# A change to a kernel

A Trainium2 kernel in Tile. Each change is traced through the code before it is run; then its result is given, and at the end why.

## The inputs

From the reference program:

~~~python
D_MODEL = 1024
BATCH = 1
SEQ = 256
DEPTH = 2
N_EVEN = (DEPTH + 1) // 2
N_ODD = DEPTH // 2
EPS = 1e-6
GLA_HEADS = 4
GLA_DK = 64
GLA_DV = 128
GLA_RANK = 16
GLA_TAU = 16.0
GLA_CHUNK = 64
GLA_QK = GLA_HEADS * GLA_DK
GLA_V = GLA_HEADS * GLA_DV
SWA_HEADS = 8
SWA_KV_HEADS = 2
SWA_HEAD_DIM = 64
SWA_GROUP = SWA_HEADS // SWA_KV_HEADS
WINDOW = 128
SWA_BLOCK = 128
SWA_Q = SWA_HEADS * SWA_HEAD_DIM
SWA_KV = SWA_KV_HEADS * SWA_HEAD_DIM
N_BUCKETS = 32
MAX_DISTANCE = 128
IN_SPLITS = (GLA_QK, GLA_QK, GLA_V, GLA_V, GLA_RANK, SWA_Q, SWA_KV, SWA_KV)
IN_COLS = GLA_QK + GLA_QK + GLA_V + GLA_V + GLA_RANK + SWA_Q + SWA_KV + SWA_KV
MIX_OUT = GLA_V + SWA_Q
POOL_WINDOWS = (2, 4, 8, 16)
POOL_GROUP = D_MODEL // 4
D_FF = 4 * D_MODEL
DEPTH_2 = 1
PLE_DIM = 256
MOBA_HEADS = 8
MOBA_HEAD_DIM = D_MODEL // 16
MOBA_WIDTH = MOBA_HEADS * MOBA_HEAD_DIM
MOBA_BLOCK = 256
MOBA_TOPK = 3
MOBA_Q_CHUNK = 64
RET_HEADS = 4
RET_HEAD_DIM = D_MODEL // 8
RET_CHUNK = 256
def setup_inputs(seed=0):
    out = dict(first_inputs(seed))
    for name, value in second_inputs(seed + 1).items():
        if name != "x":
            out[name + "_2"] = value
    return out
def setup_inputs(seed=0):
    import zlib
    import numpy as np
    out = dict(_drawn_inputs(seed))
    spreads = {}
    factors = {'gla_b_gate': 6.075,
     'gla_norm_w': 5.666,
     'attn_sinks': 8.0,
     'attn_norm_2': 3.161,
     'ret_norm_2': 7.448,
     'ffn_norm_2': 11.904,
     'conv_b_2': 31.371,
     'ple_norm_2': 200.0,
     'final_norm_2': 23.822,
     'p_2': 8.0,
     'w_ple_2': 8.0,
     'w_ple_gate_2': 8.0}
    for name, (base, spread) in spreads.items():
        noise = np.random.default_rng([zlib.crc32(name.encode()), seed]).standard_normal(out[name].shape)
        drawn = base * np.exp(spread * noise) if base else spread * noise
        out[name] = __import__('jax').numpy.asarray(drawn.astype(out[name].dtype))
    for name, factor in factors.items():
        out[name] = (out[name] * factor).astype(out[name].dtype)
    return out
~~~

## The kernel

This version passes the check below. Parts that the changes do not touch are left out, as marked.

~~~python
# ... lines 1 to 4 stand in the diff
from concourse import mybir
from concourse.masks import make_identity
from concourse._compat import with_exitstack
F32 = mybir.dt.float32
F32R = mybir.dt.float32r
BF16 = mybir.dt.bfloat16
I32 = mybir.dt.int32
AF = mybir.ActivationFunctionType
ALU = mybir.AluOpType
AX = mybir.AxisListType
P = 128
S = 256
D = 1024
KC = 8
UNIT = 2048
HALF = 1024
# ... lines 21 to 26 stand in the diff
    u = k // (P * kper)
    return w.reshape(u, kper, P, n).transpose(0, 2, 1, 3).reshape(u, P, kper * n)
def bform(w, nper=2 * P):
    k, n = w.shape
    u = n // nper
    return w.reshape(k // P, P, u, nper).transpose(2, 1, 0, 3).reshape(u, P, (k // P) * nper)
def cols(v):
    return v.reshape(-1, P).T
COL = {}
def _col_layout():
    at = 0
# ... lines 38 to 46 left out
def buckets(dist):
    half = 16
# ... lines 49 to 66 left out
    sm = np.ones((P, 2 * S), np.float32)
# ... lines 68 to 77 left out
    dec = np.where(t >= 0, np.exp(log_g[None, :, None] * np.maximum(t, 0)), 0.0) * P ** -0.5
# ... lines 79 to 86 left out
def pack(inputs):
# ... lines 88 to 101 left out
    out["ada_bp"] = np.stack([a["ada_b"][1, 0][:D], a["ada_b"][1, 0][D : 2 * D]])
    cp = [cols(a["c"][0])]
    for l in range(2):
        for j in range(2):
            cp += [cols(a["norm_w"][l, j]), cols(a["ada_b"][l, j][:D]), cols(a["ada_b"][l, j][D : 2 * D])]
    cp += [cols(a["attn_norm_2"][0]), cols(a["ffn_norm_2"][0]), cols(a["ple_norm_2"][0])]
# ... lines 108 to 114 stand in the diff
        w[:, :256], w[:, 256:512], w[:, 512:1024], w[:, 1024:1536], w[:, 1536:1552], w[:, 1552:2064], w[:, 2064:2192], w[:, 2192:2320],
    )
    sqh = sq.reshape(D, 2, 4, 64).transpose(0, 2, 1, 3).reshape(D, 512)
    out["wa"] = kform(np.concatenate([gv, gg], axis=1), 2)
# ... lines 119 to 127 stand in the diff
    w = a["w_in_2"][0]
    mq, mk, mv, rq, rk, rv, rg = (w[:, i * 512 : (i + 1) * 512] for i in range(7))
    out["w_vv"] = kform(np.concatenate([mv, rv], axis=1), 2)
    out["w_qk"] = np.concatenate([bform(mq), bform(mk), bform(rq), bform(rk)], axis=0)
    out["w_rg"] = kform(rg, 4)
    out["w_out_2"] = kform(a["w_out_2"][0], 2)
# ... lines 134 to 141 left out
class Ada:
    pass
class Job:
    def __init__(self, load, parts):
        self.load, self.parts = load, list(parts)
    def fetch(self):
# ... lines 148 to 153 stand in the diff
        v = lambda t: t.rearrange("p (k n) -> p k n", k=self.per)
        self.parts = [(v(h), v(l)) for _, h, l in parts]
# ... lines 156 to 161 stand in the diff
    def __init__(self, ctx, tc, a, out):
        self.tc, self.nc, self.a, self.out = tc, tc.nc, a, out
        PS = bass.MemoryType.PSUM
        pool = lambda name, bufs=1, **k: ctx.enter_context(tc.tile_pool(name=name, bufs=bufs, **k))
        self.cp = pool("const")
        self.rawp = pool("raw", 6)
        self.wp = pool("split", 17)
        self.hp = pool("acts", 2)
        self.gp = pool("work", 14)
        self.tp = pool("small", 24)
# ... lines 172 to 178 stand in the diff
    def by_hand(self):
        return self.tc.manual_schedule(engines={mybir.EngineType.DVE, mybir.EngineType.Activation})
    def table(self, name="natural_log_exp_and_others"):
        self.tc.keep_in_program_order(self.nc.scalar.preload_act_table_set(name))
    def name(self, s):
        self.uid += 1
        return f"{s}_{self.uid}"
    def g(self, shape, name="g", dtype=F32):
        n = int(np.prod(shape[1:]))
        assert n <= (2048 if dtype == BF16 else 1024)
        t = self.gp.tile([shape[0], n], dtype, tag="g", name=self.name(name))
        if len(shape) == 2:
# ... lines 191 to 203 stand in the diff
        at, n = COL[name]
        return self.colpack[:, at : at + n] if i is None else self.colpack[:, at + i : at + i + 1]
    def row(self, tensor_ap, n, name):
        t = self.g([P, n], name) if n >= 512 else self.cp.tile([P, n], F32, name=name)
        self.dma(t, bass.AP(tensor=tensor_ap.tensor, offset=tensor_ap.offset, ap=[[0, P], [1, n]]))
        return t
    def bg(self, n=1, ahead=1):
        for _ in range(n):
            if not self.bgq:
                return
            for j in self.bgq[:ahead]:
                j.fetch()
            self.bgq[0].parts.pop(0)()
            if not self.bgq[0].parts:
                self.bgq.pop(0)
# ... lines 219 to 221 left out
    def take(self, job, ahead=1):
        while job in self.bgq:
            self.bg(1, ahead)
        return job.w
    def unit_job(self, src, k, n=UNIT):
        def load():
            job.upper, job.lower, job.w = self.unit_halves(self.fetch(src, n), k)
        def part(i):
# ... lines 230 to 235 stand in the diff
        self.nc.vector.tensor_sub(lo, src, hi.bitcast(F32))
    def fetch(self, src, n=UNIT):
        raws = [self.rawp.tile([P, HALF], F32, tag="raw", name=self.name("raw")) for _ in range(0, n, HALF)]
        for i, t in enumerate(raws):
            self.dma(t, src[:, i * HALF : i * HALF + HALF])
        return raws
    def unit_halves(self, raws, k):
        tile = lambda s: self.wp.tile([P, HALF], F32R, tag="half", name=self.name(s))
# ... lines 244 to 247 left out
    def unit(self, src, k, n=UNIT):
# ... lines 249 to 258 left out
    def aform(self, out, xT, w, tb, ks, first, last, c0=0):
        n = out.shape[-1]
        ts = slice(tb * P, tb * P + P)
        for i, (kx, kw) in enumerate(ks):
# ... lines 263 to 272 left out
        for i, (kx, kw) in enumerate(ks):
# ... lines 274 to 280 left out
    def acts(self, name="hT"):
        return (
            self.hp.tile([P, KC, S], F32R, tag="hh", name=self.name(name)),
            self.hp.tile([P, KC, S], F32R, tag="hl", name=self.name(name)),
        )
    def rsig(self, out, ms, scale, eps):
        t = self.sm(int(np.prod(out.shape[1:])), "ln")
        if len(out.shape) == 3:
            t = t.rearrange("p (a b) -> p a b", a=out.shape[1])
        self.nc.scalar.activation(t, ms, AF.Ln, bias=eps, scale=scale)
        self.nc.scalar.activation(out, t, AF.Exp, scale=-0.5)
    def squares(self, src, vector=False):
# ... lines 293 to 299 left out
    def root(self, t):
        r = self.sm(1, "r")
        self.rsig(r, t, 1.0 / D, self.eps)
        return r
    def rms(self, src, vector=False):
# ... lines 305 to 309 left out
    def chain(self, tb, xT, A, B=None, x=None, r=None, how="d"):
# ... lines 311 to 324 left out
        def turn(together=False, shared=False):
# ... lines 326 to 353 left out
    def update(self, tb, acc, G=None):
# ... lines 355 to 366 left out
        ts = [self.g([P, 512], "gy") for _ in range(2)]
# ... lines 368 to 388 left out
            def load():
                job.w = self.fetch(a["ada_ss"][l, j, kc])
# ... lines 391 to 397 left out
            def load():
                if i == 0:
                    o.acc[key] = self.ap.tile([P, D], F32, tag="acc", name=self.name("racc"))
                    nc.gpsimd.memset(o.acc[key], 0.0)
                    nc.gpsimd.dma_start(o.acc[key][0:1, :], bias)
                job.w = self.fetch(src[i])
# ... lines 404 to 435 left out
        o.acc = {}
        o.ss, o.ab = ss, ab
# ... lines 438 to 446 left out
    def finals(self, accs, xT, units, mid, end, first=True):
        ws = [u() for u, _ in units]
        while self.bgq:
            self.bg()
        for tb in range(2):
# ... lines 452 to 455 left out
    def tok_split(self, src, xT, kc0, tb, scale=None):
# ... lines 457 to 469 left out
        cp = self.cp
        self.ident = cp.tile([P, P], F32, name="ident")
# ... lines 472 to 476 left out
        self.eps = cp.tile([P, 1], F32, name="eps")
# ... lines 478 to 481 left out
        self.dma(self.crow, bass.AP(tensor=a["c"].tensor, offset=a["c"].offset, ap=[[0, P], [1, D]]))
# ... lines 483 to 485 left out
        for tb in range(2):
# ... lines 487 to 498 left out
    def scores(self, tb, q, k, bias, nsink, order, fill=0):
        nc = self.nc
        nk = P * (tb + 1)
        per = 512 // nk
        s = [self.g([P, 4, S], "sc") for _ in range(2)]
        nm = self.sm(8, "nm")
        den = self.sm(8, "den")
        for p0 in range(0, 8, per):
            hh = order[p0 : p0 + per]
# ... lines 508 to 521 left out
        if nsink is not None:
            es = self.sm(8, "es")
            nc.vector.tensor_sub(es, nm, nsink)
            nc.scalar.activation(es, es, AF.Exp)
            nc.vector.tensor_add(den, den, es)
# ... lines 527 to 538 stand in the diff
                for i in range(4):
                    nc.tensor.transpose(b[:, i], s[hg][:, i, kb * P : kb * P + P], self.ident)
                nc.scalar.copy(pT[:, kb], b)
        def products():
            o = self.bank("o").rearrange("p (h d) -> p h d", h=8)
            for p in range(8):
# ... lines 545 to 555 stand in the diff
            def load():
                job.w = [self.g([P, D], "ada") for _ in range(2)]
                for t in range(2):
                    self.dma(job.w[t], a["ada_ss"][0, 0, kc][:, t * D : t * D + D])
            job = Job(load, [lambda: None])
            return job
# ... lines 562 to 568 left out
        self.bgq = jobs
# ... lines 570 to 575 left out
        xT = self.acts("h0")
# ... lines 577 to 579 left out
        for tb in range(2):
            nc.vector.tensor_scalar_mul(xn[tb], self.x[tb], rs[tb])
        def turn(h):
            for tb in range(2):
                b = self.bank("tr")
                for i in range(4):
                    kc = 4 * h + i
                    nc.tensor.transpose(b[:, i * P : i * P + P], xn[tb][:, kc * P : kc * P + P], self.ident)
                nc.scalar.copy(xnT[h][:, :, tb * P : tb * P + P], b.rearrange("p (a b) -> p a b", a=4))
# ... lines 589 to 613 left out
        accs = self.accs()
# ... lines 615 to 623 left out
        banks = [self.bank("fm").rearrange("p (a b) -> p a b", a=2) for _ in range(4)]
        for i in range(4):
# ... lines 626 to 638 left out
            wb = weights(wbs[i], low)
# ... lines 640 to 644 left out
            if i == 2:
                o.wg = self.g([16, S], "wg")
                self.dma(o.wg, a["gla_wg"])
                o.smask = self.g([P, 512], "smask")
                self.dma(o.smask, a["smask"])
                o.cmask = self.cp.tile([P, P], I32, name="cmask")
# ... lines 651 to 864 stand in the diff
        end(accs)
    def pooling(self, ad):
        nc, a = self.nc, self.a
        o = Ada()
        pT = self.acts("pl")
        band = [self.g([P, 2, 4, P], "band"), self.g([P, 1, 4, P], "band")]
        src = a["band"].rearrange("p (b g t) -> p b g t", b=3, g=4)
# ... lines 872 to 874 left out
        def load():
            upper, lower, o.w = self.unit_halves(self.fetch(a["pool_w"]), 8)
            o.acc = self.accs()
            for f in upper:
                f()
            def rest():
                for f in lower:
                    f()
            return rest
        halves = [slice(i * 512, i * 512 + 512) for i in range(2)]
        def scaled(tb):
            h = self.g([P, D], "ht")
            ht.append(h)
            for hs in halves:
                nc.vector.tensor_mul(h[:, hs], self.x[tb][:, hs], ad.Arow[:, hs])
# ... lines 890 to 909 left out
        o.load, o.scaled, o.norm, o.pool, o.mix = load, scaled, norm, pool, mix
# ... lines 911 to 913 left out
        allk = [(k, k) for k in range(KC)]
# ... lines 915 to 926 left out
        def load():
            fetch()
            for u in range(len(srcs)):
                upper(u)
                lower(u)
        o.fetch, o.upper, o.lower = fetch, upper, lower
        def run(tb, post=None, between=None):
# ... lines 934 to 955 left out
        o.load, o.run = load, run
        return o
    def mlp(self, l, xT, en, mid, end):
        nc, a = self.nc, self.a
        allk = [(k, k) for k in range(KC)]
        E, R = self.E, self.R
# ... lines 962 to 977 left out
        accs = None
        down = lambda d: self.unit(a["w2"][l, d], 2)
        ks = [(0, 0), (1, 1)]
        for u in range(E, 16):
            post(u, first[0] if u == E else up(u))
            d = u - E
            w = down(d)
            if accs is None:
# ... lines 986 to 992 stand in the diff
    def mixer2_entry(self, xT):
        nc, a = self.nc, self.a
        o = Ada()
        def load():
            o.ws = [self.unit(a["w_vv"][u], 2) for u in range(4)]
            o.accs = self.accs()
            o.mv, o.rv = self.g([P, 2, 512], "mv"), self.g([P, 2, 512], "rv")
        def run(tb, between=None):
# ... lines 1001 to 1006 left out
        o.load, o.run = load, run
        return o
    def mixer2(self, xT, en, mid, end):
        nc, a = self.nc, self.a
        allk = [(k, k) for k in range(KC)]
        en.run(1)
        mv, rv = en.mv, en.rv
        both = self.g([P, 10, P], "alibi", BF16)
# ... lines 1015 to 1021 left out
        def project(dst, i, j, scale=1.0):
# ... lines 1023 to 1032 left out
        mT = self.acts("m2")
        half = lambda h: slice((h % 2) * 64, (h % 2) * 64 + 64)
# ... lines 1035 to 1038 left out
        order = [0, 2, 4, 6, 1, 3, 5, 7]
        def m_scores(tb):
            return self.scores(
                tb,
                lambda h, tb: mq[half(h), h // 2, tb * P : tb * P + P],
                lambda h, nk: mk[half(h), h // 2, :nk],
                alibi,
                None,
# ... lines 1047 to 1053 stand in the diff
        self.dma(dec, a["decay"].rearrange("p (h t) -> p h t", h=4))
        s0 = m_scores(0)
        project(rq, 2, 0)
        m_values(0, s0)
        s1 = m_scores(1)
# ... lines 1059 to 1064 left out
        for hg in range(2):
# ... lines 1066 to 1075 left out
        ws = [self.unit(a["w_rg"][u], 4) for u in range(2)]
        gw = self.g([P, 2, 512], "rgw")
# ... lines 1078 to 1108 left out
        accs = self.accs()
        for tb in range(2):
# ... lines 1111 to 1113 left out
    def ffn(self, xT, en, mid, end):
        nc, a = self.nc, self.a
        allk = [(k, k) for k in range(KC)]
# ... lines 1117 to 1136 left out
        E, R = 4, 4
# ... lines 1138 to 1140 left out
        accs = None
# ... lines 1142 to 1163 left out
        pT = (ph[:, 0], ph[:, 1])
        self.split(pT[0], pT[1], pr.rearrange("p (a b) -> p a b", a=2))
        out = [self.g([P, D], "ple") for _ in range(2)]
        def half(tb):
            for h in range(2):
                hs = slice(h * 512, h * 512 + 512)
                b = self.bank("ple")
                self.aform(b, pT, w, tb, [(0, 0), (1, 1)], True, True, hs.start)
                nc.scalar.copy(out[tb][:, hs], b)
        return out, half
    def run(self):
        nc, a = self.nc, self.a
        self.setup()
        ad = {(l, j): self.ada(l, j, self.r_pool if (l, j) == (1, 0) else None) for l in range(2) for j in range(2)}
        E = self.E
        def link(chain, en, fill=0):
            turn = chain(1)
            en.load()
            def between():
                turn()
                self.bg(fill, 2)
            en.run(0, between=between)
        h1 = self.acts("h1")
        e1 = self.entry([a["w1"][0, u] for u in range(E)], h1)
        def c1(tb, accs):
            self.update(tb, accs[tb], ad[0, 0].G)
            return self.chain(tb, h1, ad[0, 1].A, ad[0, 1].B, how="m")
        d = ad[1, 0]
        def end1(accs):
            fin = lambda f: Job(None, [f])
            self.bgq = (
                ad[0, 1].g_jobs()
                + d.p_jobs()
                + [fin(ad[0, 1].g_fin)]
                + d.q_jobs()
                + [fin(d.p_fin)]
                + d.g_jobs()
                + [fin(d.q_fin)]
# ... lines 1202 to 1208 stand in the diff
            pl = box["pl"] = self.pooling(d)
            with self.by_hand():
                self.update(0, accs[0], ad[0, 1].G)
                sq = self.squares(self.x[0])
                pl.scaled(0)
                r = self.root(sq)
# ... lines 1215 to 1217 left out
        def end(accs):
# ... lines 1219 to 1222 left out
            G, A, B = d.G, ad[1, 1].A, ad[1, 1].B
            with self.by_hand():
                e3.upper(0)
                mul, add = self.gated(1, accs[1], ad[0, 1].G)
# ... lines 1227 to 1268 left out
        self.bgq = ad[1, 1].g_jobs() + [Job(None, [lambda: None, ad[1, 1].g_fin])]
# ... lines 1270 to 1315 left out
                def __init__(g, tb, at, n):
                    g.tb, g.n, g.hs = tb, n, slice(at, at + n)
                    g.b = self.bank("pg")[:, :n]
                    for u in range(4):
                        self.aform(g.b, box["h6"], ws[u], tb, [(2 * u, 0), (2 * u + 1, 1)], u == 0, u == 3, at)
# ... lines 1321 to 1327 left out
                def sums(g, ss):
                    nc.scalar.activation(g.sg, self.x[g.tb][:, g.hs], AF.Square, accum_out=ss)
                def scaled(g, o):
                    x = self.x[g.tb][:, g.hs]
                    nc.vector.tensor_mul(o[:, g.hs], x, box["fin2"][:, g.hs])
# ... lines 1333 to 1394 left out
~~~

## The check

Each version is built for the chip and then run in the instruction-level simulator with its race detector on. The run must end, and the outputs must be finite and agree with the reference within bounds. A version can fail by a data race, a semaphore race, a deadlock, NaN or inf, wrong values, a read of memory that it has not written, or a refusal by the build. The simulator fills memory that was never written with NaN and refuses most reads of bytes that still belong to an earlier tile. Tile gives a tile its slot at its first write; tiles of one tag take their slots in the order in which the code first writes them, while other ready work may be reordered; a deadlock over slots is found when the kernel is built. The race detector takes semaphore waits and drains, with what follows from them, as order. Queue order serves between TensorE's matmuls and transposes, except in the row-tile case below; on another engine it does not order a compute instruction's write after an earlier compute instruction's read, whatever the distance. It also counts as data races, when nothing orders them, two engines on one PSUM bank and 32-partition quadrant, reads included; two matmuls from different row tiles of one tiling mode into one bank and quadrant; and two Pool instructions in which different Q7 cores both read or both write the same 16 partitions, the cores being counted from each operand's start partition. A wait on an engine's compute instruction covers its earlier compute instructions. Most reads of SBUF or PSUM bytes last written under another tensor's name are refused, padding included.

## Change 1, to the kernel above

~~~diff
--- before.py
+++ after.py
@@ -1,4 +1,4 @@
-from contextlib import ExitStack
+from contextlib import ExitStack, nullcontext
 import numpy as np
 import concourse.bass as bass
 import concourse.tile as tile
@@ -21,6 +21,7 @@
 EPS = 1e-6
 GN_EPS = 1e-5
 WINDOWS = (2, 4, 8, 16)
+HEADS = [0, 1, 4, 5, 2, 3, 6, 7]
 NEG = -1e30
 def kform(w, kper):
     k, n = w.shape
@@ -108,7 +109,7 @@
     cp += [cols(a["conv_w_2"][0][k]) for k in range(3)] + [cols(a["conv_b_2"][0]), cols(a["gla_b_gate"][0]), cols(a["gla_norm_w"][0])]
     out["colpack"] = np.concatenate(cp, axis=1)
     out["rowpack"] = np.concatenate(
-        [a["final_norm_w"], a["pool_scale"][0], a["final_norm_2"], a["ret_norm_2"][0], a["attn_sinks"][0], a["norm_w"][1, 0]]
+        [a["final_norm_w"], a["pool_scale"][0], a["final_norm_2"], a["ret_norm_2"][0], a["attn_sinks"][0][HEADS], a["norm_w"][1, 0]]
     )
     w = a["attn_w_in"][0]
     gq, gk, gv, gg, glr, sq, sk, sv = (
@@ -119,9 +120,11 @@
     out["wb"] = kform(np.concatenate([gq, gk, sk, sv, sqh[:, :128], glr, np.zeros((D, 112), np.float32)], axis=1), 2)
     out["wsq1"] = bform(sqh[:, 128:256], P)[0]
     out["wsq2"] = bform(sqh[:, 256:512])[0]
-    out["w_out"] = kform(a["attn_w_out"][0], 2)
+    wo = a["attn_w_out"][0]
+    wo = np.concatenate([wo[:512], wo[512:].reshape(8, 64, D)[HEADS].reshape(512, D)])
+    out["w_out"] = kform(wo, 2)
     out["gla_wg"] = a["gla_w_gate"][0]
-    out["rel_bias"] = a["rel_bias"]
+    out["rel_bias"] = a["rel_bias"][:, HEADS]
     out["pool_w"] = a["pool_w"][0].reshape(4, 2, P, 256).transpose(2, 0, 1, 3).reshape(P, UNIT)
     out["w1"] = np.stack([bform(a["mlp_w1"][l]) for l in range(2)])
     out["w2"] = np.stack([kform(a["mlp_w2"][l], 2) for l in range(2)])
@@ -148,6 +151,12 @@
         if self.load:
             self.load()
             self.load = None
+FILL = (1, 0, 1, 1, 1, 0, 4, 1, 0, 0, 2, 0, 2, 0, 2, 1, 1, 3, 0, 0, 2, 3, 2, 4, 10, 6, 0, 1, 1)
+MLP_FILL = (4, 4, 3, 4, 2, 4, 2, 4, 3, 4, 4, 5)
+LINK_FILL = 9
+AHEAD = 4
+ORDER = "gggwmgwmmmwwmmmm"
+PLAIN = (True, False)
 class Weights:
     def __init__(self, parts, k):
         self.per = k // len(parts)
@@ -156,6 +165,14 @@
     def chunk(self, k, c0, c1):
         h, l = self.parts[k // self.per]
         return h[:, k % self.per, c0:c1], l[:, k % self.per, c0:c1]
+class Sums:
+    def __init__(self, banks):
+        self.banks, self.shape = banks, (P, 512 * len(banks))
+    def __getitem__(self, at):
+        a, b, _ = at[1].indices(self.shape[1])
+        i = a // 512
+        assert b <= 512 * i + 512
+        return self.banks[i][:, a - 512 * i : b - 512 * i]
 class Net:
     E = 4
     R = 4
@@ -172,7 +189,7 @@
         self.dgp = pool("diag", 2)
         self.ap = pool("rows", 2)
         self.bgq = []
-        self.accp = pool("acc", 2, space=PS)
+        self.accp = pool("acc", 4, space=PS)
         self.wkp = pool("wk", 4, space=PS)
         self.dp = pool("dram", 1, space=bass.MemoryType.DRAM)
         self.uid = 0
@@ -191,13 +208,17 @@
             return t
         if len(shape) == 3:
             return t.rearrange("p (a b) -> p a b", a=shape[1])
+        if len(shape) == 5:
+            return t.rearrange("p (a b c d) -> p a b c d", a=shape[1], b=shape[2], c=shape[3])
         return t.rearrange("p (a b c) -> p a b c", a=shape[1], b=shape[2])
     def sm(self, n, name="s"):
         return self.tp.tile([P, 16], F32, tag="sm", name=self.name(name))[:, :n]
     def bank(self, name="bk"):
         return self.wkp.tile([P, 512], F32, tag="wk", name=self.name(name))
     def accs(self):
-        return [self.accp.tile([P, D], F32, tag="acc", name=self.name("acc")) for _ in range(2)]
+        return [Sums([self.acc_bank() for _ in range(2)]) for _ in range(2)]
+    def acc_bank(self):
+        return self.accp.tile([P, 512], F32, tag="acc", name=self.name("acc"))
     def dma(self, out, in_):
         self.nc.sync.dma_start(out, in_)
     def col(self, name, i=None):
@@ -230,6 +251,14 @@
             job.upper[i]()
             job.lower[i]()
         job = Job(load, [lambda i=i: part(i) for i in range(n // HALF)])
+        return job
+    def plain_job(self, src, k):
+        def load():
+            ts = [self.wp.tile([P, HALF], F32, tag="half", name=self.name("plain")) for _ in range(2)]
+            for i, t in enumerate(ts):
+                self.dma(t, src[:, i * HALF : i * HALF + HALF])
+            job.w = ts
+        job = Job(load, [lambda: None])
         return job
     def split(self, hi, lo, src):
         self.nc.scalar.copy(hi, src)
@@ -527,12 +556,13 @@
         rd = self.sm(8, "rd")
         nc.vector.reciprocal(rd, den)
         return s, rd
-    def values(self, tb, state, v, order):
+    def values(self, tb, state, v, order, ow):
         nc = self.nc
         s, rd = state
         pTs = []
+        both = self.g([P, 2, 1, 4, P], "pT") if tb == 0 else None
         for hg in range(2):
-            pT = self.g([P, tb + 1, 4, P], "pT")
+            pT = both[:, hg] if tb == 0 else self.g([P, 2, 4, P], "pT")
             pTs.append(pT)
             for kb in range(tb + 1):
                 b = self.bank("pt").rearrange("p (a b) -> p a b", a=4)
@@ -545,11 +575,10 @@
                 h = order[p]
                 for kb in range(tb + 1):
                     nc.tensor.matmul(o[:, h], pTs[p // 4][:, kb, p % 4], v(h, kb), start=kb == 0, stop=kb == tb)
-            ow = self.g([P, 512], "ow")
             nc.vector.tensor_mul(ow.rearrange("p (h d) -> p h d", h=8), o, rd[:, :, None].to_broadcast([P, 8, 64]))
             return ow
         return products
-    def hybrid_start(self, ad):
+    def hybrid_start(self, ad, jsq):
         nc, a = self.nc, self.a
         o = Ada()
         def ss_job(kc):
@@ -651,214 +680,330 @@
                 self.dma(o.cmask, a["cmask"])
                 o.flip = self.cp.tile([P, P], F32, name="flip")
                 self.dma(o.flip, a["flip"])
+            if i == 3:
                 o.bias = [self.g([P, 4, S], "bias") for _ in range(2)]
                 for t in range(2):
                     by_query = bass.AP(tensor=scr.tensor, offset=scr.offset + 4 * t * 384, ap=[[1, P], [384, 4], [1, S]])
                     self.dma(o.bias[t], by_query)
-            if i == 3:
-                o.gw = self.g([P, 2, 512], "gw")
-                self.table("silu_and_others")
+                o.w1 = self.take(jsq[0], 3)
+                o.gv = self.g([P, 2, 512], "gv")
                 for tb in range(2):
-                    nc.scalar.activation(o.gw[:, tb], accs[tb][:, 512:], AF.Silu)
-                self.table()
-            for f in (7, 6, 5, 4, 3, 2, 1, 0):
-                self.bform(banks[f // 2][:, f % 2], xT, wb, f * P, [(2 * i, 0), (2 * i + 1, 1)], i == 0 and f % 2 == 1, i == 3)
-                if i == 3 and f == 6:
-                    o.glr = self.cp.tile([16, S], F32, name="glr")
-                    nc.scalar.copy(o.glr, banks[3][:16, 1])
-                    o.sq = self.g([P, 4, S], "sq")
-                    nc.scalar.activation(o.sq[:, 0], banks[3][:, 0], AF.Copy, scale=0.125)
-                if i == 3 and f == 4:
-                    for t in range(2):
-                        nc.tensor.matmul(banks[3][:, t], o.wg[:, t * P : t * P + P], o.glr, start=True, stop=True)
+                    nc.vector.tensor_copy(o.gv[:, tb], accs[tb][:, :512])
+                o.w2 = self.take(jsq[1], 3)
+            with self.tc.manual_schedule(engines={mybir.EngineType.PE}) if i == 3 else nullcontext():
+                for f in (7, 6, 5, 4, 3, 2, 1, 0):
+                    self.bform(banks[f // 2][:, f % 2], xT, wb, f * P, [(2 * i, 0), (2 * i + 1, 1)], i == 0 and f % 2 == 1, i == 3)
+                    if i == 3 and f == 6:
+                        o.glr = self.cp.tile([16, S], F32, name="glr")
+                        nc.scalar.copy(o.glr, banks[3][:16, 1])
+                        o.sq = self.g([P, 4, S], "sq")
+                        nc.scalar.activation(o.sq[:, 0], banks[3][:, 0], AF.Copy, scale=0.125)
+                    if i == 3 and f == 4:
+                        for t in range(2):
+                            nc.tensor.matmul(banks[3][:, t], o.wg[:, t * P : t * P + P], o.glr, start=True, stop=True)
         nc.vector.tensor_scalar_mul(o.sink, o.sink, -1.0)
         o.xT, o.accs, o.banks = xT, accs, banks
         return o
     def hybrid(self, ad, nxt, mid, end):
         nc, a = self.nc, self.a
         jsq = [self.unit_job(a["wsq1"], KC, 1024), self.unit_job(a["wsq2"], KC)]
-        jwo = [self.unit_job(a["w_out"][u], 2) for u in range(4)]
+        jwo = [(self.plain_job if PLAIN[u // 2] else self.unit_job)(a["w_out"][u], 2) for u in range(4)]
         g, m = ad.g_jobs(), nxt.s_jobs()
-        self.bgq = jsq + g[:2] + jwo[:2] + g[2:] + jwo[2:] + m
+        its = {"g": iter(g), "w": iter(jwo), "m": iter(m)}
+        self.bgq = jsq + [next(its[c]) for c in ORDER]
         with self.tc.manual_schedule(engines={mybir.EngineType.DVE, mybir.EngineType.Activation, mybir.EngineType.SP}):
-            o = self.hybrid_start(ad)
-        xT, accs0, banks = o.xT, o.accs, o.banks
-        wg, smask, cmask, sink, flip, bias = o.wg, o.smask, o.cmask, o.sink, o.flip, o.bias
-        allk = [(k, k) for k in range(KC)]
-        sq, lg = o.sq, banks[3]
-        gw = o.gw
-        gv = self.g([P, 2, 512], "gv")
-        skT = self.g([P, 2, S], "skv")
-        az = self.g([P, 2, S], "az")
-        la = self.g([P, 2, S], "la")
-        cs = self.g([P, 2 * S], "cs")
-        k_sb = self.g([P, 2, S], "gk")
-        q_sb = self.g([P, 2, S], "gq")
-        e1, e2, e3f = (self.g([P, 2 * S], f"e{i}") for i in (1, 2, 3))
-        flat = lambda t: t.rearrange("p a b -> p (a b)")
-        chunks = lambda t: t.rearrange("p (c t) -> p c t", c=8)
-        sv = self.g([P, 2, P], "sv")
-        ke = self.g([P, 2, 2, P], "ke")
-        mT = self.acts()
-        aTs = []
-        for tb in range(2):
-            aTs.append(self.g([P, 2, 2, P], "aT"))
-            nc.gpsimd.memset(aTs[tb].rearrange("p a b c -> p (a b c)"), 0.0)
-        half = lambda h: slice((h // 4) * 64, (h // 4) * 64 + 64)
-        order = list(range(8))
-        def window(b, hh, nk, qk):
-            for i, h in enumerate(hh):
-                nc.tensor.matmul(b[:, i], *qk(h), start=i == 0, stop=False, skip_group_check=True)
-            r = bias[hh[0] // 4][:, hh[0] % 4 : hh[-1] % 4 + 1, S - nk : S]
-            nc.tensor.matmul(b, flip, r, start=False, stop=True, skip_group_check=True)
-        def win_scores(tb, fill):
-            return self.scores(
-                tb,
-                lambda h, tb: sq[half(h), h % 4, tb * P : tb * P + P],
-                lambda h, nk: skT[half(h), 0, :nk],
-                window,
-                sink,
-                order,
-                fill,
-            )
-        def win_values(tb, st):
-            return self.values(tb, st, lambda h, kb: sv[:, kb, half(h)], order)
-        qt, kt = (t.rearrange("p (a b) -> p a b", a=2) for t in (e1, e2))
-        def within(tb):
-            ts = slice(tb * P, tb * P + P)
-            for hf in range(2):
-                hp = slice(hf * 64, hf * 64 + 64)
-                b = self.bank("at")[:, :S].rearrange("p (h i) -> p h i", h=2)
-                for blk in range(2):
-                    nc.tensor.matmul(b[:, blk], kt[hp, blk, ts], qt[hp, blk, ts], start=True, stop=True)
-                nc.vector.copy_predicated(aTs[tb][:, hf], cmask[:, None, :].to_broadcast([P, 2, P]), b)
-        states = [None]
-        def state(c):
-            b = self.bank("ds")[:, :S].rearrange("p (a e) -> p a e", a=2)
-            ps = slice((c % 2) * 64, (c % 2) * 64 + 64)
-            for h in range(4):
-                hp, blk = (h % 2) * 64, h // 2
-                nc.tensor.matmul(
-                    b[hp : hp + 64, blk], ke[ps, c // 2, blk, hp : hp + 64], gv[ps, c // 2, h * P : h * P + P], start=True, stop=True
-                )
-            t = self.g([P, 2, P], "st")
-            if c == 0:
-                nc.vector.tensor_copy(t, b)
-            else:
-                for blk in range(2):
-                    nc.vector.scalar_tensor_tensor(
-                        t[:, blk], states[c][:, blk], dec[:, blk * 4 + c : blk * 4 + c + 1], b[:, blk], ALU.mult, ALU.add
+            o = self.hybrid_start(ad, jsq)
+            xT, accs0, banks = o.xT, o.accs, o.banks
+            wg, smask, cmask, sink, flip, bias = o.wg, o.smask, o.cmask, o.sink, o.flip, o.bias
+            allk = [(k, k) for k in range(KC)]
+            sq, lg = o.sq, banks[3]
+            gv, w1, w2 = o.gv, o.w1, o.w2
+            flat = lambda t: t.rearrange("p a b -> p (a b)")
+            chunks = lambda t: t.rearrange("p (c t) -> p c t", c=8)
+            def pair(name):
+                t = self.g([P, 2, 2 * S], name)
+                return t[:, 0], t[:, 1]
+            two = lambda t: t.rearrange("p (a b) -> p a b", a=2)
+            az, la = map(two, pair("al"))
+            cs, e3f = pair("ce")
+            k_sb, q_sb = map(two, pair("kq"))
+            e1, e2 = pair("ee")
+            skT, ke = pair("sk")
+            skT, ke = two(skT), ke.rearrange("p (t a f) -> p t a f", t=2, a=2)
+            small = self.g([P, 8, P], "small")
+            sv = small[:, :2]
+            states = [None] + [small[:, 2 * c + 2 : 2 * c + 4] for c in range(3)]
+            ogs, ows = pair("og"), pair("ow")
+            mT = self.acts()
+            aT_ = self.g([P, 2, 2 * S], "aT")
+            nc.gpsimd.memset(flat(aT_), 0.0)
+            aTs = [aT_[:, tb].rearrange("p (a b c) -> p a b c", a=2, b=2) for tb in range(2)]
+            half = lambda h: slice((h // 2 % 2) * 64, (h // 2 % 2) * 64 + 64)
+            block = lambda h: h // 4 * 2 + h % 2
+            class Window:
+                def __init__(w, tb):
+                    w.tb, w.nk = tb, P * (tb + 1)
+                    w.s = [self.g([P, 4, S], "sc") for _ in range(2)]
+                    w.nm, w.den = self.sm(8, "nm"), self.sm(8, "den")
+                    w.b, w.pT = {}, {}
+                def pairs(w, i):
+                    return (2 * i, 2 * i + 1) if w.tb == 0 else (i,)
+                def scores(w, i):
+                    ts = slice(w.tb * P, w.tb * P + P)
+                    for j in w.pairs(i):
+                        b = self.bank("sc")[:, : 2 * P] if w.tb == 0 else self.acc_bank()
+                        b = w.b[j] = b.rearrange("p (a b) -> p a b", a=2)
+                        for n in range(2):
+                            h = 2 * j + n
+                            nc.tensor.matmul(b[:, n], sq[half(h), block(h), ts], skT[half(h), 0, : w.nk], start=n == 0, stop=False, skip_group_check=True)
+                        r = bias[j // 2][:, 2 * (j % 2) : 2 * (j % 2) + 2, S - w.nk : S]
+                        nc.tensor.matmul(b, flip, r, start=False, stop=True, skip_group_check=True)
+                def stat(w, i):
+                    for j in w.pairs(i):
+                        m = self.sm(2, "m")
+                        hs = slice(2 * j, 2 * j + 2)
+                        nc.vector.tensor_reduce(m, w.b[j], axis=AX.X, op=ALU.max)
+                        nc.vector.scalar_tensor_tensor(w.nm[:, hs], m, -1.0, sink[:, hs], ALU.mult, ALU.min)
+                def exp(w, i):
+                    for h in [h for j in w.pairs(i) for h in (2 * j, 2 * j + 1)]:
+                        at = slice(h, h + 1)
+                        nc.scalar.activation(w.s[h // 4][:, h % 4, : w.nk], w.b[h // 2][:, h % 2], AF.Exp, bias=w.nm[:, at], accum_out=w.den[:, at])
+                def sums(w):
+                    es = self.sm(8, "es")
+                    nc.vector.tensor_sub(es, w.nm, sink)
+                    nc.scalar.activation(es, es, AF.Exp)
+                    nc.vector.tensor_add(w.den, w.den, es)
+                    w.rd = self.sm(8, "rd")
+                    nc.vector.reciprocal(w.rd, w.den)
+                def turn(w, hg, kb):
+                    b = self.bank("pt").rearrange("p (a b) -> p a b", a=4)
+                    for n in range(4):
+                        nc.tensor.transpose(b[:, n], w.s[hg][:, n, kb * P : kb * P + P], self.ident)
+                    if len(w.pT) % 2 == 0:
+                        w.t = self.g([P, 2, 4 * P], "pT")
+                    pT = w.pT[hg, kb] = w.t[:, len(w.pT) % 2].rearrange("p (a b) -> p a b", a=4)
+                    nc.scalar.copy(pT, b)
+                def values(w):
+                    o = self.bank("o").rearrange("p (h d) -> p h d", h=8)
+                    for h in range(8):
+                        for kb in range(w.tb + 1):
+                            nc.tensor.matmul(o[:, h], w.pT[h // 4, kb][:, h % 4], sv[:, kb, half(h)], start=kb == 0, stop=kb == w.tb)
+                    w.o = o
+                def scaled(w):
+                    ow = ows[w.tb].rearrange("p (h d) -> p h d", h=8)
+                    nc.vector.tensor_mul(ow, w.o, w.rd[:, :, None].to_broadcast([P, 8, 64]))
+            qt, kt = (t.rearrange("p (a b) -> p a b", a=2) for t in (e1, e2))
+            def within(tb):
+                ts = slice(tb * P, tb * P + P)
+                bs = []
+                for hf in range(2):
+                    hp = slice(hf * 64, hf * 64 + 64)
+                    b = self.bank("at")[:, :S].rearrange("p (h i) -> p h i", h=2)
+                    for blk in range(2):
+                        nc.tensor.matmul(b[:, blk], kt[hp, blk, ts], qt[hp, blk, ts], start=True, stop=True)
+                    bs.append(b)
+                for hf in range(2):
+                    nc.vector.copy_predicated(aTs[tb][:, hf], cmask[:, None, :].to_broadcast([P, 2, P]), bs[hf])
+            def state(c):
+                b = self.bank("ds")[:, :S].rearrange("p (a e) -> p a e", a=2)
+                ps = slice((c % 2) * 64, (c % 2) * 64 + 64)
+                for h in range(4):
+                    hp, blk = (h % 2) * 64, h // 2
+                    nc.tensor.matmul(
+                        b[hp : hp + 64, blk], ke[ps, c // 2, blk, hp : hp + 64], gv[ps, c // 2, h * P : h * P + P], start=True, stop=True
                     )
-            states.append(t)
-        def outputs(tb, fill):
-            aT = aTs[tb]
-            og = self.g([P, 2, 2, P], "og")
-            ss = self.sm(4, "ss").rearrange("p (a b) -> p a b", a=2)
-            cs_ = [c for c in (2 * tb, 2 * tb + 1) if c > 0]
-            os_ = []
-            for hf in range(2):
-                hp = slice(hf * 64, hf * 64 + 64)
-                o = self.bank("og")[:, :S].rearrange("p (h e) -> p h e", h=2)
-                os_.append(o)
-                for blk in range(2):
-                    h = 2 * blk + hf
-                    nc.tensor.matmul(o[:, blk], aT[:, hf, blk], gv[:, tb, h * P : h * P + P], start=True, stop=False, skip_group_check=True)
-                    for c in cs_:
-                        cp_ = slice((c % 2) * 64, (c % 2) * 64 + 64)
+                t = states[c + 1]
+                if c == 0:
+                    nc.vector.tensor_copy(t, b)
+                else:
+                    for blk in range(2):
+                        nc.vector.scalar_tensor_tensor(
+                            t[:, blk], states[c][:, blk], dec[:, blk * 4 + c : blk * 4 + c + 1], b[:, blk], ALU.mult, ALU.add
+                        )
+            class Linear:
+                def __init__(l, tb):
+                    l.tb = tb
+                    l.og = ogs[tb].rearrange("p (a b e) -> p a b e", a=2, b=2)
+                    l.ss = self.sm(4, "ss").rearrange("p (a b) -> p a b", a=2)
+                    cs_ = [c for c in (2 * tb, 2 * tb + 1) if c > 0]
+                    l.os = []
+                    for hf in range(2):
+                        hp = slice(hf * 64, hf * 64 + 64)
+                        o = self.bank("og")[:, :S].rearrange("p (h e) -> p h e", h=2)
+                        l.os.append(o)
+                        for blk in range(2):
+                            h = 2 * blk + hf
+                            nc.tensor.matmul(
+                                o[:, blk], aTs[tb][:, hf, blk], gv[:, tb, h * P : h * P + P], start=True, stop=False, skip_group_check=True
+                            )
+                            for c in cs_:
+                                cp_ = slice((c % 2) * 64, (c % 2) * 64 + 64)
+                                q = qt[hp, blk, c * 64 : c * 64 + 64]
+                                nc.tensor.matmul(o[cp_, blk], q, states[c][hp, blk], start=False, stop=c == cs_[-1], skip_group_check=True)
+                        for blk in range(2):
+                            nc.scalar.activation(l.og[:, blk, hf], o[:, blk], AF.Square, accum_out=l.ss[:, blk, hf : hf + 1])
+                def root(l):
+                    l.r = self.sm(4, "r").rearrange("p (a b) -> p a b", a=2)
+                    self.rsig(l.r, l.ss, 1.0 / P, self.eps)
+                def gated(l):
+                    g4 = gw[:, l.tb].rearrange("p (a b e) -> p a b e", a=2, b=2)
+                    for hf in range(2):
+                        for blk in range(2):
+                            nc.vector.scalar_tensor_tensor(
+                                l.og[:, blk, hf], l.os[hf][:, blk], l.r[:, blk, hf : hf + 1], g4[:, blk, hf], ALU.mult, ALU.mult
+                            )
+            ws = []
+            plain = [self.g([P, 4, S], "mT") if p else None for p in PLAIN]
+            def product(tb, u):
+                if tb == 0:
+                    ws.append(self.take(jwo[u], AHEAD))
+                if plain[u // 2] is None:
+                    self.aform(accs[tb], mT, ws[u], tb, [(2 * u, 0), (2 * u + 1, 1)], u == 0, u == 3)
+                    return
+                for k in range(2):
+                    kx = 2 * u + k
+                    l = plain[u // 2][:, kx % 4, tb * P : tb * P + P]
+                    for c in range(0, D, 512):
                         nc.tensor.matmul(
-                            o[cp_, blk], qt[hp, blk, c * 64 : c * 64 + 64], states[c][hp, blk], start=False, stop=c == cs_[-1], skip_group_check=True
+                            accs[tb][:, c : c + 512], l, ws[u][k][:, c : c + 512], start=kx == 0, stop=kx == 7, skip_group_check=True
                         )
-                for blk in range(2):
-                    nc.scalar.activation(og[:, blk, hf], o[:, blk], AF.Square, accum_out=ss[:, blk, hf : hf + 1])
-            self.bg(fill, 3)
-            r = self.sm(4, "r").rearrange("p (a b) -> p a b", a=2)
-            self.rsig(r, ss, 1.0 / P, self.eps)
-            g4 = gw[:, tb].rearrange("p (a b e) -> p a b e", a=2, b=2)
-            for hf in range(2):
-                for blk in range(2):
-                    nc.vector.scalar_tensor_tensor(
-                        og[:, blk, hf], os_[hf][:, blk], r[:, blk, hf : hf + 1], g4[:, blk, hf], ALU.mult, ALU.mult
-                    )
-            return og.rearrange("p a b e -> p (a b e)")
-        ws = []
-        def product(tb, u):
-            if tb == 0:
-                ws.append(self.take(jwo[u], 3))
-            self.aform(accs[tb], mT, ws[u], tb, [(2 * u, 0), (2 * u + 1, 1)], u == 0, u == 3)
-        with self.by_hand():
-            w1 = self.take(jsq[0], 3)
-            for tb in range(2):
-                nc.vector.tensor_copy(gv[:, tb], accs0[tb][:, :512])
-            w2 = self.take(jsq[1], 3)
+            def turned(src, i, tb, scale=1.0):
+                if plain[i] is None:
+                    self.tok_split(src, mT, 4 * i, tb, None if i else scale)
+                    return
+                b = self.bank("mt").rearrange("p (a b) -> p a b", a=4)
+                for f in range(4):
+                    nc.tensor.transpose(b[:, f], src[:, f * P : f * P + P], self.ident)
+                nc.scalar.activation(plain[i][:, :, tb * P : tb * P + P], b, AF.Identity, scale=scale)
+            fill = iter(FILL)
+            bg = lambda: self.bg(next(fill, 0), AHEAD)
+            hand = ExitStack()
+            hand.enter_context(self.tc.manual_schedule(engines={mybir.EngineType.PE}))
+            nc.scalar.copy(skT, banks[2])
             for b in range(2):
                 nc.scalar.activation(az[:, b], lg[:, b], AF.Abs, bias=self.col("bg", b))
+            for b in range(2):
                 nc.vector.tensor_scalar(la[:, b], lg[:, b], self.col("bg", b), 0.0, op0=ALU.add, op1=ALU.min)
             nc.scalar.activation(az, az, AF.Exp, scale=-1.0)
             nc.scalar.activation(az, az, AF.Ln, bias=1.0)
-            nc.scalar.copy(skT, banks[2])
-            nc.scalar.copy(k_sb, banks[1])
-            self.bg(1, 3)
+            bg()
             nc.vector.tensor_sub(la, la, az)
             nc.vector.tensor_tensor_scan(cs, smask, flat(la), 0.0, ALU.mult, ALU.add)
+            bg()
+            nc.scalar.copy(k_sb, banks[1])
             nc.scalar.activation(q_sb, banks[0], AF.Copy, scale=0.125)
-            b = self.bank("sq")
+            b = self.acc_bank()
             self.bform(b[:, :S], xT, w1, 0, allk, True, True)
-            b2 = self.bank("sq").rearrange("p (a b) -> p a b", a=2)
-            for f in range(2):
-                self.bform(b2[:, f], xT, w2, f * P, allk, True, True)
             nc.vector.tensor_sub(chunks(e3f), chunks(cs)[:, :, 63:64].to_broadcast([P, 8, 64]), chunks(cs))
+            bg()
             nc.scalar.activation(e2, cs, AF.Exp, scale=-1.0 / 16)
             nc.scalar.activation(e1, cs, AF.Exp, scale=1.0 / 16)
+            nc.scalar.activation(sq[:, 1], b[:, :S], AF.Copy, scale=0.125)
             nc.scalar.activation(e3f, e3f, AF.Exp, scale=1.0 / 16)
             dec = self.sm(8, "dec")
             nc.scalar.activation(dec, chunks(cs)[:, :, 63], AF.Exp, scale=1.0 / 16)
-            self.bg(1, 3)
+            gw = self.g([P, 2, 512], "gw")
+            self.table("silu_and_others")
+            for tb in range(2):
+                nc.scalar.activation(gw[:, tb], accs0[tb][:, 512:], AF.Silu)
+            self.table()
             nc.vector.tensor_mul(e2, e2, flat(k_sb))
             nc.vector.tensor_mul(e1, e1, flat(q_sb))
             nc.vector.tensor_mul(e3f, e3f, flat(k_sb))
-            nc.scalar.activation(sq[:, 1], b[:, :S], AF.Copy, scale=0.125)
-            self.bg(2, 3)
+            bg()
+            wins = [Window(0), Window(1)]
             b = self.bank("sv")
             for tb in range(2):
                 nc.tensor.transpose(b[:, tb * P : tb * P + P], skT[:, 1, tb * P : tb * P + P], self.ident)
             nc.scalar.copy(sv, b[:, :S].rearrange("p (a b) -> p a b", a=2))
-            nc.scalar.activation(sq[:, 2:4], b2, AF.Copy, scale=0.125)
+            wins[0].scores(0)
+            wins[0].stat(0)
+            bg()
+            wins[0].exp(0)
             within(0)
+            bg()
+            wins[1].scores(0)
+            wins[1].stat(0)
+            bg()
+            wins[1].exp(0)
             b = self.bank("ke").rearrange("p (t a f) -> p t a f", t=2, a=2)
             for tb in range(2):
                 for blk in range(2):
                     nc.tensor.transpose(b[:, tb, blk], e3f[:, blk * S + tb * P : blk * S + tb * P + P], self.ident)
             nc.scalar.copy(ke, b)
-            s0 = win_scores(0, 1)
             within(1)
-            for c in range(3):
-                state(c)
-                self.bg(1, 3)
-            ow0 = win_values(0, s0)
-            s1 = win_scores(1, 1)
+            bg()
+            wins[1].scores(1)
+            wins[1].stat(1)
+            bg()
+            wins[1].exp(1)
+            state(0)
+            bg()
+            for f in range(2):
+                b = self.bank("sq")
+                self.bform(b[:, :S], xT, w2, f * P, allk, True, True)
+                nc.scalar.activation(sq[:, 2 + f], b[:, :S], AF.Copy, scale=0.125)
+                state(1 + f)
+                bg()
+            wins[0].scores(1)
+            wins[0].stat(1)
+            bg()
+            wins[0].exp(1)
+            wins[0].turn(0, 0)
+            wins[1].turn(0, 0)
+            wins[1].turn(0, 1)
+            wins[1].scores(2)
+            wins[1].stat(2)
+            bg()
+            wins[0].sums()
+            bg()
+            wins[1].exp(2)
+            lin = [Linear(0)]
+            lin[0].root()
+            lin[0].gated()
+            bg()
+            wins[0].turn(1, 0)
+            wins[0].values()
+            wins[0].scaled()
+            bg()
+            wins[1].scores(3)
+            wins[1].stat(3)
+            bg()
+            turned(ogs[0], 0, 0, self.col("gnw"))
+            bg()
+            wins[1].exp(3)
+            wins[1].sums()
+            bg()
             accs = self.accs()
-            og0 = outputs(0, 1)
-            self.bg(1, 3)
-            ow0 = ow0()
-            self.tok_split(og0, mT, 0, 0, self.col("gnw"))
-            self.bg(1, 3)
-            self.tok_split(ow0, mT, 4, 0)
+            turned(ows[0], 1, 0)
+            bg()
             product(0, 0)
-            og1 = outputs(1, 2)
-            self.bg(2, 3)
+            bg()
+            wins[1].turn(1, 0)
+            wins[1].turn(1, 1)
+            lin.append(Linear(1))
+            lin[1].root()
+            lin[1].gated()
+            bg()
             product(0, 1)
-            ow1 = win_values(1, s1)
-            self.bg(2, 3)
+            bg()
+            wins[1].values()
+            wins[1].scaled()
+            bg()
             product(0, 2)
-            self.tok_split(og1, mT, 0, 1, self.col("gnw"))
-            self.bg(2, 3)
-            ow1 = ow1()
+            bg()
+            turned(ogs[1], 0, 1, self.col("gnw"))
+            bg()
             product(0, 3)
-            self.tok_split(ow1, mT, 4, 1)
-            self.bg(2, 3)
-            while self.bgq:
-                self.bg(1, 3)
+            bg()
+            turned(ows[1], 1, 1)
+            bg()
+            while g[-1] in self.bgq:
+                self.bg(1, AHEAD)
             ad.g_fin()
+            hand.close()
+        while self.bgq:
+            self.bg(1, AHEAD)
         mid(accs)
         for u in range(4):
             product(1, u)
@@ -986,7 +1131,7 @@
                 accs = self.accs()
             for tb in range(2):
                 self.aform(accs[tb], sT[d], w, tb, ks, d == 0, False)
-            self.bg(3 + d % 2 if l == 0 else 4)
+            self.bg(MLP_FILL[d] if l == 0 else 4)
         n0 = 16 - R
         units = [(lambda d=d: down(d), ks) for d in range(n0, 16)]
         self.finals(accs, lambda i: sT[n0 + i], units, lambda: mid(accs), lambda: end(accs), first=False)
@@ -1047,7 +1192,8 @@
                 order,
             )
         def m_values(tb, st):
-            ow = self.values(tb, st, lambda h, kb: mv[:, kb, h * 64 : h * 64 + 64], order)()
+            ow = self.g([P, 512], "ow")
+            self.values(tb, st, lambda h, kb: mv[:, kb, h * 64 : h * 64 + 64], order, ow)()
             self.tok_split(ow, mT, 0, tb)
         rq, rk = self.g([P, 4, S], "rq"), self.g([P, 4, S], "rk")
         dec = self.g([P, 4, S], "dec")
@@ -1202,7 +1348,7 @@
                 + ad[1, 1].s_jobs()
                 + [fin(d.g_fin)]
             )
-            link(lambda tb: c1(tb, accs), e1, 6)
+            link(lambda tb: c1(tb, accs), e1, LINK_FILL)
         self.hybrid(ad[0, 0], ad[0, 1], lambda accs: c1(0, accs)(), end1)
         box = {}
         def mid(accs):
~~~

### Trace

1. Hunks in order.
- Imports `nullcontext`; adds `HEADS = [0, 1, 4, 5, 2, 3, 6, 7]`.
- `pack`: permutes sinks, `rel_bias` columns and the SWA rows of `w_out` by `HEADS`.
- Constants `FILL`, `MLP_FILL`, `LINK_FILL`, `AHEAD`, `ORDER`, `PLAIN`.
- `Sums` and `acc_bank`: tag "acc" in PSUM goes from 2 slots of two banks to 4 slots of one bank.
- `g`: five-dimensional view.
- `plain_job`: F32 tiles by DMA in tag "half".
- `values`: shared `pT` at `tb == 0`, `ow` passed in.
- `hybrid_start`: `bias`, `gv`, `w1`, `w2` at `i == 3`; manual PE order; Silu removed.
- `hybrid`: rewritten; paired "g" tiles, `Window`, `Linear`, fp32 `plain` path, new bank order in "wk" and "acc".
- `mlp`, `m_values`, `link`: fill counts, `ow`.

2. Does the head permutation agree everywhere? Position h holds original head `HEADS[h]`, whose kv half is `HEADS[h] // 4` and whose `sqh` block is `HEADS[h] % 4`. h=1: original 1, half 0, block 1; code `h // 2 % 2` = 0, `h // 4 * 2 + h % 2` = 1. h=2: original 4, half 1, block 0; code 1, 0. h=5: original 3, half 0, block 3; code 0, 3. h=7: original 7, half 1, block 3; code 1, 3. Sinks, bias and `wo` rows carry the same order, and the printed code uses them only in `hybrid_start` and `hybrid`.

3. Do two row tiles meet in one bank? In `Window.scores` a bank holds heads 2j and 2j+1, which share `h // 2 % 2`, hence one row tile. `within` and `Linear` take a bank per `hf`; `state` uses one `ps` per bank. The `flip` matmul contracts over all 128 partitions, which is another tiling mode.

4. Written bits in `scores`. `start=n == 0` clears the bank, head 1 overwrites its own columns, and `flip` with `start=False` adds on both. Width is 2×128 at tb 0 and 2×256 = 512 at tb 1, one bank. Bias slice for j=3: `bias[1][:, 2:4]`, positions 6 and 7. `wins[0].scores(0)` and `wins[1].scores(0..1)` need blocks 0 and 1, both written earlier; blocks 2 and 3 are written in the `for f` loop ahead of `wins[0].scores(1)`.

5. Can the four "acc" slots deadlock? `accs0` fills all four. The `[:, :512]` banks are last read by the `gv` copies at `i == 3`; the `[:, 512:]` banks by the Silu. The fifth tile, `b = self.acc_bank()` for `w1`, takes a slot freed by a `gv` copy, and its reader `sq[:, 1]` stands before the Silu on ScalarE without needing it. The four `wins[1]` banks each have `stat` and `exp` written before the next is opened. `accs = self.accs()` is first written in `product(0, 0)`, after `wins[1].exp(3)`. No cycle arises.

6. The four "wk" slots. `banks[0..3]` hold all of them; their last readers are the `skT`, `az`/`la`, `k_sb` and `q_sb` lines, none needing a new "wk" tile. Then "sv", two "sc", two "at": the fifth waits for the `sv` copy, which precedes `exp(0)`. At `Linear(0)` two "og" banks follow three "pt" banks whose copies are earlier on ScalarE. `gated` releases them before `turn(1, 0)` and `values` need more than two. Banks taken by background jobs are in left-out lines.

7. Two engines on `lg`. `az[:, 1]` on ScalarE and `la[:, 0]` on VectorE both read `banks[3]`, one bank, all quadrants. The Trainium skill, "PSUM — Partial Sum Buffer", counts read against read as a collision. Both are one tile, and Tile puts a wait between same-bank accesses of two engines within a tile. Program order has both Abs first, then both `tensor_scalar`, so the waits run one way. `stat` then `exp` are further linked through `w.nm`; `Square` then `gated` through `ss` and `r`.

8. Does tag "g" exceed 14 live tiles? At the end of `hybrid_start`: `wg`, `smask`, `bias`×2, `gv`, `sq` = 6, with `wg` freed after the gate matmuls; the start's other tiles are in left-out lines. First writes follow: `aT` 6, `sk` 7, `al` 8, `ce` 9 (the scan frees `smask` and `al`: 7), `kq` 8, `ee` 9, `gw` 10; the three muls free `kq`: 9. `small` 10, `wins[0].s[0]` 11, `wins[1].s[0]` 12; the `ke` transposes free `ce`: 11. `wins[0].s[1]` 12, first `pT` 13, its transposes free `wins[0].s[0]`: 12. Second `pT` 13, `wins[1].s[0]` freed: 12. `wins[1].s[1]` 13, `og` 14. `Linear(0)` needs that 14th slot only for its Squares. `wins[0].s[1]` and the first `pT` then go: 12; `ow` 13; `scores(3)` frees `sq`, `bias[1]`. `bias[0]` was already freed at `wins[1].scores(1)`, so every count from there is one too high; the peak is 13. `sk` goes after `scores(3)`; `plain[0]` and the last `pT` fit.

9. Shared tiles: is each part written before it is read? `small[:, :2]` is `sv`; `states[1..3]` are rows 2:4, 4:6, 6:8, written by `state(0..2)` before either `Linear`. `ke` is written before `state(0)`, `dec` before `state(1)`. `w.pT` order for tb 1: (0,0), (0,1) in one tile, (1,0), (1,1) in a second. `aT_` is zeroed whole by one memset. `ogs[tb]` and `ows[tb]` are contiguous 512-column halves, filled before `turned`. In `values`, `both` is 2·1·4·128 = 1024, within the assert.

10. The plain path. `PLAIN[0]` covers u = 0, 1, so kx = 0..3; `plain[0][:, kx, ts]` is F32 and `ws[u][k]` is an F32 `[128, 1024]` tile holding chunk 2u+k of `kform(wo, 2)`. `start=kx == 0` clears each of the two banks separately, and c = 0, 512 meets the `Sums` assert. u = 2, 3 go to `aform` with first false and add on set bits; `mT` chunks 4..7 come from `tok_split(.., 4, tb, None)`. Chunks 0..3 of `mT` stay unwritten and are unread by `ks`. The `gnw` scale is a per-partition column on the feature axis, applied to all four heads, since `GLA_DV` is 128. How `aform` and `update` index a `Sums` is in left-out lines.

11. The queue. `ORDER` has 4 g, 4 w, 8 m; the passing code's `g[:2]`, `g[2:]` fits four, while the list lengths are left out. `MLP_FILL` has 12 entries and d runs 0..11. `FILL` is guarded by `next(fill, 0)`. `take` pulls any `jwo[u]` not yet run, and `g[-1]` is drained before `ad.g_fin()`. Live counts in "half" (17), "raw" (6) and "sm" (24) under `AHEAD = 4` depend on left-out job bodies and cannot be formed.

12. Weighing. No printed line yields a certain fault. The possible one is a slot deadlock under fixed order on four engines, from background jobs in "half", "raw" or "wk". The riskiest new access is `b = self.acc_bank()` while `accs0` holds all four slots; the line `nc.vector.tensor_copy(o.gv[:, tb], accs[tb][:, :512])` frees two beforehand. The version is expected to pass.

Verdict before the run: it passes the check (chance of passing: 66 in 100).

### Result

The version passed the check.

## Why change 1 passed

A near version failed with a data race:

~~~text
PsumBankConflict: PSUM bank conflict (core 0): PE WRITE(sc_163_838) and the earlier PE WRITE(sc_163_838) both use PSUM bank 7, partitions 0-31, and nothing orders them: the earlier instruction is PE instruction #334 and engine PE is only synchronized with PE instructions through #292. PSUM collision: two Tensor Engine matmuls from different row tiles (stationary operands at SBUF partitions 0 and 64, tiling mode 64x128) write the same PSUM bank quadrant (partitions 0-127 and 0-127) without ordering. The PE array runs different row tiles of one tiling mode concurrently; on trn2 this is NRT error 1004 (PSUM_COLLISION) at 4 or more fp32 columns per matmul and silently wrong sums at 1-2 columns.
[cut]
~~~

From that version to this one:

~~~diff
--- before.py
+++ after.py
@@ -22,4 +22,5 @@
 GN_EPS = 1e-5
 WINDOWS = (2, 4, 8, 16)
+HEADS = [0, 1, 4, 5, 2, 3, 6, 7]
 NEG = -1e30
 def kform(w, kper):
@@ -109,5 +110,5 @@
     out["colpack"] = np.concatenate(cp, axis=1)
     out["rowpack"] = np.concatenate(
-        [a["final_norm_w"], a["pool_scale"][0], a["final_norm_2"], a["ret_norm_2"][0], a["attn_sinks"][0].reshape(2, 4).T.reshape(8), a["norm_w"][1, 0]]
+        [a["final_norm_w"], a["pool_scale"][0], a["final_norm_2"], a["ret_norm_2"][0], a["attn_sinks"][0][HEADS], a["norm_w"][1, 0]]
     )
     w = a["attn_w_in"][0]
@@ -121,8 +122,8 @@
     out["wsq2"] = bform(sqh[:, 256:512])[0]
     wo = a["attn_w_out"][0]
-    wo = np.concatenate([wo[:512], wo[512:].reshape(2, 4, 64, D).transpose(1, 0, 2, 3).reshape(512, D)])
+    wo = np.concatenate([wo[:512], wo[512:].reshape(8, 64, D)[HEADS].reshape(512, D)])
     out["w_out"] = kform(wo, 2)
     out["gla_wg"] = a["gla_w_gate"][0]
-    out["rel_bias"] = a["rel_bias"].reshape(-1, 2, 4).transpose(0, 2, 1).reshape(-1, 8)
+    out["rel_bias"] = a["rel_bias"][:, HEADS]
     out["pool_w"] = a["pool_w"][0].reshape(4, 2, P, 256).transpose(2, 0, 1, 3).reshape(P, UNIT)
     out["w1"] = np.stack([bform(a["mlp_w1"][l]) for l in range(2)])
@@ -738,35 +739,34 @@
             nc.gpsimd.memset(flat(aT_), 0.0)
             aTs = [aT_[:, tb].rearrange("p (a b c) -> p a b c", a=2, b=2) for tb in range(2)]
-            half = lambda h: slice((h % 2) * 64, (h % 2) * 64 + 64)
+            half = lambda h: slice((h // 2 % 2) * 64, (h // 2 % 2) * 64 + 64)
+            block = lambda h: h // 4 * 2 + h % 2
             class Window:
                 def __init__(w, tb):
                     w.tb, w.nk = tb, P * (tb + 1)
-                    w.per = 512 // w.nk
                     w.s = [self.g([P, 4, S], "sc") for _ in range(2)]
                     w.nm, w.den = self.sm(8, "nm"), self.sm(8, "den")
                     w.b, w.pT = {}, {}
+                def pairs(w, i):
+                    return (2 * i, 2 * i + 1) if w.tb == 0 else (i,)
                 def scores(w, i):
                     ts = slice(w.tb * P, w.tb * P + P)
-                    if w.tb == 0:
-                        b = self.bank("sc")
-                    else:
-                        b = self.acc_bank()
-                    b = w.b[i] = b.rearrange("p (a b) -> p a b", a=w.per)
-                    for n in range(w.per):
-                        h = w.per * i + n
-                        nc.tensor.matmul(b[:, n], sq[half(h), h // 2, ts], skT[half(h), 0, : w.nk], start=n == 0, stop=False, skip_group_check=True)
-                    h = w.per * i
-                    r = bias[h // 4][:, h % 4 : h % 4 + w.per, S - w.nk : S]
-                    nc.tensor.matmul(b, flip, r, start=False, stop=True, skip_group_check=True)
+                    for j in w.pairs(i):
+                        b = self.bank("sc")[:, : 2 * P] if w.tb == 0 else self.acc_bank()
+                        b = w.b[j] = b.rearrange("p (a b) -> p a b", a=2)
+                        for n in range(2):
+                            h = 2 * j + n
+                            nc.tensor.matmul(b[:, n], sq[half(h), block(h), ts], skT[half(h), 0, : w.nk], start=n == 0, stop=False, skip_group_check=True)
+                        r = bias[j // 2][:, 2 * (j % 2) : 2 * (j % 2) + 2, S - w.nk : S]
+                        nc.tensor.matmul(b, flip, r, start=False, stop=True, skip_group_check=True)
                 def stat(w, i):
-                    m = self.sm(w.per, "m")
-                    hs = slice(w.per * i, w.per * i + w.per)
-                    nc.vector.tensor_reduce(m, w.b[i], axis=AX.X, op=ALU.max)
-                    nc.vector.scalar_tensor_tensor(w.nm[:, hs], m, -1.0, sink[:, hs], ALU.mult, ALU.min)
+                    for j in w.pairs(i):
+                        m = self.sm(2, "m")
+                        hs = slice(2 * j, 2 * j + 2)
+                        nc.vector.tensor_reduce(m, w.b[j], axis=AX.X, op=ALU.max)
+                        nc.vector.scalar_tensor_tensor(w.nm[:, hs], m, -1.0, sink[:, hs], ALU.mult, ALU.min)
                 def exp(w, i):
-                    for n in range(w.per):
-                        h = w.per * i + n
+                    for h in [h for j in w.pairs(i) for h in (2 * j, 2 * j + 1)]:
                         at = slice(h, h + 1)
-                        nc.scalar.activation(w.s[h // 4][:, h % 4, : w.nk], w.b[i][:, n], AF.Exp, bias=w.nm[:, at], accum_out=w.den[:, at])
+                        nc.scalar.activation(w.s[h // 4][:, h % 4, : w.nk], w.b[h // 2][:, h % 2], AF.Exp, bias=w.nm[:, at], accum_out=w.den[:, at])
                 def sums(w):
                     es = self.sm(8, "es")
~~~

The exposed place is `Window.scores`, where two 64-row matmuls share one PSUM bank. The deciding rule is in the message and in the Trainium skill, "PSUM — Partial Sum Buffer", and they agree: row tiles of one tiling mode may not write one bank and quadrant unordered, and queue order does not serve.

The near version had `half = lambda h: slice((h % 2) * 64, ...)` and, at `tb == 0`, four heads in one `self.bank("sc")`. Their `sq[half(h), h // 2, ts]` operands start at partitions 0, 64, 0, 64. That matches "SBUF partitions 0 and 64, tiling mode 64x128" on `sc_163_838`; the pair is likely heads 0 and 1. At 128 columns per matmul, a chip would give error 1004 (not run).

This version takes a bank per pair in `for j in w.pairs(i)` and uses `h // 2 % 2`, which is equal for heads 2j and 2j+1. Each bank sees one row tile; `flip` spans 128 rows, another mode. `HEADS` reorders sinks, `rel_bias` and `wo` to match, and `block(h)` picks the right query block: position 2 is head 4, half 1, block 0.

The earlier kernel was protected by `h // 4`, which is constant over each bank's four or two heads.

The trace in hindsight. Step 3 decided it: each "sc" bank holds heads sharing `h // 2 % 2`; step 2 confirmed the permutation.

Step 12 ranked `self.acc_bank()` riskiest; the near version's failure points to the score banks instead.

Steps 6, 8, 10 and 11 rested on left-out lines: background jobs' banks, other "g" tiles beyond the recounted 13, `Sums` indexing in `aform` and `update`, and job list lengths, where "fits four" was a guess. The result settles these for the build and simulator: no slot deadlock in "g", "half", "raw", "sm", "wk" or "acc". The trace named no second fault.

To carry over. When a change regroups heads into PSUM banks with 64-row matmuls, list the stationary operand's start partition of each 64-row matmul per bank and quadrant, and within one tiling mode require one value unless a wait or an explicit drain orders them. Then check that every host-side permutation (sinks, bias, output rows) follows the new head order.
